# A change to a kernel

A Trainium2 kernel in raw Bass. Each change is traced through the code before it is run; then its result is given, and at the end why.

## The inputs

From the reference program:

~~~python
D_MODEL = 1024
BATCH = 1
SEQ = 1024
DEPTH = 2
N_A_LAYERS = DEPTH // 2
N_B_LAYERS = DEPTH - N_A_LAYERS
POOL_WINDOWS = (2, 4, 8, 16)
N_POOL_GROUPS = len(POOL_WINDOWS)
POOL_GROUP = D_MODEL // N_POOL_GROUPS
HEAD_DIM = 64
N_HEADS = D_MODEL // HEAD_DIM
N_KV_HEADS = 4
GQA_GROUP = N_HEADS // N_KV_HEADS
WINDOW = 128
BLOCK = 128
ROPE_THETA = 10000.0
D_FF = ((8 * D_MODEL + 3 * 256 - 1) // (3 * 256)) * 256
PLE_DIM = 256
RMS_EPS = 1e-6
NEG_INF = -1e30
kernel_name = "yoco_pool_swa_sink_hybrid"
_drawn_inputs = setup_inputs
def setup_inputs(seed: int = 0) -> dict:
    key = jax.random.key(seed)
    ks = jax.random.split(key, 20)
    f32 = jnp.float32
    def nrm(k, shape, fan_in):
        return jax.random.normal(k, shape, f32) * (fan_in ** -0.5)
    def gain(k, shape):
        return 1.0 + 0.05 * jax.random.normal(k, shape, f32)
    return {
        "x": jax.random.normal(ks[0], (BATCH, SEQ, D_MODEL), f32),
        "p": jax.random.normal(ks[1], (DEPTH, BATCH, SEQ, PLE_DIM), f32),
        "mix_pre_g": gain(ks[2], (DEPTH, D_MODEL)),
        "mix_post_g": gain(ks[3], (DEPTH, D_MODEL)),
        "ffn_pre_g": gain(ks[4], (DEPTH, D_MODEL)),
        "ffn_post_g": gain(ks[5], (DEPTH, D_MODEL)),
        "pool_w": nrm(ks[6], (N_A_LAYERS, N_POOL_GROUPS, POOL_GROUP, POOL_GROUP), POOL_GROUP),
        "pool_scale": 1.0 + 0.1 * jax.random.normal(ks[7], (N_A_LAYERS, D_MODEL), f32),
        "kv_norm_g": gain(ks[8], (D_MODEL,)),
        "w_k": nrm(ks[9], (D_MODEL, N_KV_HEADS * HEAD_DIM), D_MODEL),
        "w_v": nrm(ks[10], (D_MODEL, N_KV_HEADS * HEAD_DIM), D_MODEL),
        "w_q": nrm(ks[11], (N_B_LAYERS, D_MODEL, N_HEADS * HEAD_DIM), D_MODEL),
        "w_o": nrm(ks[12], (N_B_LAYERS, N_HEADS * HEAD_DIM, D_MODEL), N_HEADS * HEAD_DIM),
        "sinks": 0.5 * jax.random.normal(ks[13], (N_B_LAYERS, N_HEADS), f32),
        "w_ff_gate": nrm(ks[14], (DEPTH, D_MODEL, D_FF), D_MODEL),
        "w_ff_up": nrm(ks[15], (DEPTH, D_MODEL, D_FF), D_MODEL),
        "w_ff_down": nrm(ks[16], (DEPTH, D_FF, D_MODEL), D_FF),
        "ple_norm_g": gain(ks[17], (DEPTH, D_MODEL)),
        "w_ple_gate": nrm(ks[18], (DEPTH, D_MODEL, D_MODEL), D_MODEL),
        "w_ple_proj": nrm(ks[19], (DEPTH, PLE_DIM, D_MODEL), PLE_DIM),
    }
def setup_inputs(seed=0):
    import zlib
    import numpy as np
    out = dict(_drawn_inputs(seed))
    spreads = {}
    factors = {'sinks': 8.0, 'ple_norm_g': 6.444}
    for name, (base, spread) in spreads.items():
        noise = np.random.default_rng([zlib.crc32(name.encode()), seed]).standard_normal(out[name].shape)
        drawn = base * np.exp(spread * noise) if base else spread * noise
        out[name] = __import__('jax').numpy.asarray(drawn.astype(out[name].dtype))
    for name, factor in factors.items():
        out[name] = (out[name] * factor).astype(out[name].dtype)
    return out
~~~

## The kernel

This version passes the check below. Parts that the changes do not touch are left out, as marked.

~~~python
from contextlib import ExitStack
import numpy as np
import concourse.bass as bass
from concourse import mybir
P = 128
F32 = mybir.dt.float32
F32R = mybir.dt.float32r
BF16 = mybir.dt.bfloat16
ALU = mybir.AluOpType
ACT = mybir.ActivationFunctionType
AX = mybir.AxisListType
D = 1024
SEQ = 1024
TILES = SEQ // P
PAIRS = TILES // 2
KD = D // P
HALF = 512
HEAD = 64
# ... lines 19 to 35 left out
    first, inner, before = [], [], []
# ... lines 37 to 59 left out
def trunk(nc, I, out):
    ctx = ExitStack()
    with ctx:
        credited = []
        def sem(name):
            return ctx.enter_context(nc.semaphore(name))
        def sem_c(name):
            s = sem(name)
# ... lines 68 to 109 left out
        GAIN_VIEWS = region("gain_or_late_activations", D, [("gain", [P, D], F32)], [("act_late", [P, 2, HALF], F32)])
        gain, ACT_LATE = GAIN_VIEWS["gain"], GAIN_VIEWS["act_late"]
        Z = region("Z", 186 * KIB,
# ... lines 113 to 116 left out
                   at(24, ("a11_hi", FORM, F32R), ("a11_lo", FORM, F32R), ("a12_hi", FORM, F32R), ("a12_lo", FORM, F32R),
                      ("m7", [P, HALF], F32), ("d_s4_hi", [P, 2 * P], F32R), ("d_s4_lo", [P, 2 * P], F32R),
                      ("t1_hi", PIECES, F32R), ("t2_hi", PIECES, F32R), ("t3_hi", PIECES, F32R), ("t4_hi", PIECES, F32R),
                      ("wd_hi", [P, 7, HALF], F32R), ("wd_lo", [P, 7, HALF], F32R), ("d_ab_hi", [P, 4, 2 * P], F32R),
# ... lines 121 to 128 left out
                   at(82, ("wd_raw", [P, 7, HALF], F32)), at(158, ("s2_raw", FORM, F32)), at(162, ("a22_raw", FORM, F32)),
# ... lines 130 to 134 left out
                   at(24, ("up0_last", [P, HALF], F32)),
# ... lines 136 to 159 left out
                   at(180, ("post_gain", [P, D], F32)), at(92, ("ple_sig", [P, 2, HALF], F32)),
                   at(180, ("k_rot", [P, KV_HEADS, 2, HEAD], F32), ("rope_a", [P, 256], F32), ("rope_b", [P, 256], F32)),
                   at(180, ("pt1", [P, KD, P], F32)), at(180, ("q_raw", [P, 2, HALF], F32)),
# ... lines 163 to 167 left out
        xt_hi, xt_lo = [DD["xt0_hi"], DD["xt1_hi"]], [DD["xt0_lo"], DD["xt1_lo"]]
# ... lines 169 to 175 left out
        sums = Z["sums"]
        sinks_placed = Z["sinks_placed"]
        recip = Z["recip"]
        ps = ctx.enter_context(nc.psum_tensor("ps", [P, 8, HALF], F32))
# ... lines 180 to 191 left out
        raw_loaded = [sem(f"raw_loaded{i}") for i in range(SLOTS)]
        pool_raw_loaded = [sem(f"pool_raw_loaded{j}") for j in range(2)]
        pool_w_hi, pool_w_ready = sem("pool_weight_hi_done"), sem("pool_weights_ready")
        hi_done = sem("weight_hi_done")
        w_ready = sem("weights_ready")
# ... lines 197 to 208 left out
        def cut_hi(act, base, j, dst, g=0, columns=slice(0, D)):
# ... lines 210 to 216 left out
        def cut_hi_scaled(act, base, j, dst, columns):
# ... lines 218 to 220 left out
            for n, scale in enumerate(columns):
# ... lines 222 to 224 left out
        def cut_lo_scaled(dve, base, j, dst_hi, dst_lo, columns):
            dve.wait_ge(hi_done, base + j + 1)
            width = D // len(columns)
            for n, scale in enumerate(columns):
# ... lines 229 to 236 left out
        consts_loaded = sem("consts_loaded")
        first_consts_loaded = sem("first_consts_loaded")
        pool_consts_loaded = sem("pool_consts_loaded")
        w_pool_scaled = sem("w_pool_scaled")
        x_loaded = [sem(f"x_loaded{t}") for t in range(TILES)]
        gain_loaded = sem("gain_loaded")
        post_gain_loaded = sem("post_gain_loaded")
        consts_set = sem("consts_set")
# ... lines 245 to 260 left out
        pool_gain_loaded = sem("pool_gain_loaded")
        p_loaded = [sem(f"p_loaded{p}") for p in range(2)]
        stored = sem("stored")
# ... lines 264 to 275 left out
        def normed(dve, s, i, p, row=gain, xn=xn):
# ... lines 277 to 284 left out
        def turn(pe, s, i, p):
            pe.wait_ge(s["xn"][p], s.done("xn", i))
            t_banks_read(pe, s, i, p)
            for k in range(KD):
                last = pe.transpose(banks(0)[:, k * P:(k + 1) * P], xn[p][:, k * P:(k + 1) * P], ident[:, :])
            last.then_inc(s["turned"][p], 1)
# ... lines 291 to 299 left out
        def slot_hi(act, s, i, p):
            turned_hi(act, s, i, p, xt_hi[p][:, :, :])
        def slot_lo(dve, s, i, p):
            turned_lo(dve, s, i, p, xt_hi[p][:, :, :], xt_lo[p][:, :, :])
        def staggered(eng, parts, before=(), after=(), head=True, tail=True, unrolled=False):
# ... lines 305 to 447 left out
        gain_columns = {name: [gain[:, 8 * n + k:8 * n + k + 1] for k in range(KD)] for n, name in enumerate(("kv", "q"))}
# ... lines 449 to 502 left out
        DB = {"A11": 0, "S3": 1, "A12": 2, "S4": 3, "S1": 4, "S2": 5, "A22": 6}
# ... lines 504 to 507 left out
        F = {
            "product": sem_c("ffn_product_ready"), "copied": sem_c("ffn_bank_copied"),
            "form_loaded": {n: sem(f"ffn_loaded_{n.lower()}") for n in W_RAW},
            "form_sum": {e: sem_c(f"ffn_form_summed_{e}") for e in ("vector", "pool")},
            "form_hi": sem_c("ffn_form_hi_done"), "form": {e: sem_c(f"ffn_form_ready_{e}") for e in ("vector", "pool")},
            "wd_loaded": [sem(f"ffn_loaded_down{t}") for t in range(2)], "wd_sum": sem("ffn_down_form_summed"),
            "wd_hi": sem("ffn_down_hi_done"), "wd": sem("ffn_down_weights_ready"),
            "t_hi": sem("ffn_x_form_hi_done"), "t": sem("ffn_x_form_ready"),
            "silu": sem_c("ffn_silu_done"),
            "up0": sem_c("ffn_up0_done"), "up1": sem_c("ffn_up1_done"), "act": sem_c("ffn_act_done"),
            "late_sum": sem("ffn_last_form_summed"), "late_form": sem("ffn_last_form_ready"),
            "d_sum": sem("ffn_act_form_summed"), "d_hi": sem("ffn_act_form_hi_done"), "d_form": sem("ffn_act_form_ready"),
            "down": sem("ffn_down_product_ready"), "d_copied": sem("ffn_down_bank_copied"), "summed": sem("ffn_down_summed"),
            "spilled": sem("ffn_spilled"), "back": [sem(f"ffn_back_loaded{j}") for j in range(TILES)],
            "ssum2": sem("ffn_out_ssum"), "mean2": sem("ffn_out_mean"), "rstd2": sem("ffn_out_rstd"),
            "scaled": sem("ffn_out_scaled"),
# ... lines 524 to 610 left out
        def keep_busy(pe, count, bank):
            for _ in range(count):
                pe.matmul(ps[:, bank, 0:P], ident[:, :], ident[:, :], start=True, stop=True)
        def ffn_pe_first(pe, L):
# ... lines 615 to 626 left out
            keep_busy(pe, 12, 3)
# ... lines 628 to 664 left out
        def ffn_pe_down(pe, L, g, h, beside, during=None):
            u, late = half_of(L, g, h), isinstance(g, int) and g == GROUPS - 1 and h == 1
            formed = (F["late_form"], 4 * L) if late else (F["d_form"], 4 * (u - L))
            for name, j, bank in DOWN:
# ... lines 669 to 687 left out
                rows_, b = slice(j * P, (j + 1) * P), DB[name]
                a = [x[:, rows_] for x in (DA_LAST if late else DA)[name]]
# ... lines 690 to 709 left out
        def d_his(act, L, g, h, batches=range(4)):
# ... lines 711 to 735 left out
        def wd_his(act, L, g, batches):
            r = GROUPS * L + g
            for b in batches:
                act.wait_ge(F["wd_sum"], 4 * r + (2, 2, 3, 4)[b])
                slots = slice(2 * b, min(2 * b + 2, 7))
# ... lines 741 to 765 left out
        def ffn_act_first(act, L):
# ... lines 767 to 777 left out
            for m in (3, 2):
                t_hi(m, slice(0, 3))
            fn_raw(act, L, PAIRS - 1, 1)
            for m in (3, 2):
                t_hi(m, slice(3, 4))
            t_hi(1, slice(0, 4))
            form_hi(act, "A22", L, g, t)
            copy_m7(act, L, g, t)
            t_hi(4, slice(0, 4))
# ... lines 787 to 872 left out
        def wd_los(dve, L, g, batches):
            r = GROUPS * L + g
            for b in batches:
                slots = slice(2 * b, min(2 * b + 2, 7))
# ... lines 877 to 910 left out
        def d_sums(eng, L, g, h, forms=range(4)):
# ... lines 912 to 954 left out
        def d_adds(dve, L, g, h, first_group=False, between=None):
            u, bank_of, begun = half_of(L, g, h), {x[:2]: x[2] for x in DOWN}, set()
            for k, (name, j, q, c) in enumerate(ADDS):
                dve.wait_ge(F["down"], nth_down(name, j, u))
                n = 4 * h + 2 * q + j
                dst, src = H[:, n * D + c * HALF:n * D + (c + 1) * HALF], ps[:, bank_of[name, j], :]
# ... lines 961 to 967 left out
        def ffn_dve_first(dve, L):
# ... lines 969 to 981 left out
            t_lo(3, slice(0, 3), 1, last)
            dve.wait_ge(FN["hi"], done(TILES * L + TILES - 1))
            fn_two_forms(dve, L, TILES - 1)
            t_lo(3, slice(3, 4), 3, last + 1).then_inc(F["t"], 1)
# ... lines 986 to 989 left out
            t_lo(2, slice(0, 4), 4, last + 4).then_inc(F["t"], 1)
            if L == 0:
                form_lo(dve, "S1", L, g, t)
            t_lo(1, slice(0, 4), 5, last + 4).then_inc(F["t"], 1)
            form_lo(dve, "A22", L, g, t)
            t_lo(4, slice(0, 4), 6, last + 4).then_inc(F["t"], 1)
# ... lines 996 to 1009 left out
        def ffn_dve_tile(dve, L, g, first_group=False):
            t, p, n, down = 0, preceding(g, 0), following(g, 0), g - 1
            times_up(dve, L, *p, 1)
            d_los(dve, L, down, 0)
            form_lo(dve, "S2", L, g, t)
            if first_group:
                dve.wait_ge(F["spilled"], 16 * TILES * (L + 1))
            d_adds(dve, L, down, 0, first_group)
            d_sums(dve, L, down, 1)
            d_los(dve, L, down, 1)
            d_adds(dve, L, down, 1, first_group)
            up_second_half(dve, L, g, t)
            dve.wait_ge(*ready("S2", L, *n))
            for name in ("A12", "S1"):
                form_lo(dve, name, L, *n)
            up_first_half(dve, L, g, t)
            times_up(dve, L, g, t, 0)
        def ffn_dve_second(dve, L, g):
            t, p, n = 1, (g, 0), following(g, 1)
            wd_sums(dve, L, g)
            times_up(dve, L, *p, 1)
            form_lo(dve, "A22", L, g, t)
            wd_los(dve, L, g, (0, 1))
            form_sum(dve, "S4", L, g, t)
            wd_los(dve, L, g, (2, 3))
            form_lo(dve, "S4", L, g, t)
            if not is_last(g, t):
                form_lo(dve, "A11", L, *n)
                form_sum(dve, "S3", L, *n)
            if is_last(g, t):
                up_first_half(dve, L, g, t)
                times_up(dve, L, g, t, 0)
                d_sums(dve, L, g, 0, (0, 1))
                up_second_half(dve, L, g, t)
                d_sums(dve, L, g, 0, (2, 3))
                return
            up_second_half(dve, L, g, t)
            up_first_half(dve, L, g, t)
            times_up(dve, L, g, t, 0)
            form_sum(dve, "S1", L, *n)
            form_sum(dve, "S2", L, *n)
            form_lo(dve, "S3", L, *n)
            d_sums(dve, L, g, 0)
        def ffn_post_act(act, L, j):
            f, n0 = F, TILES * L
            act.wait_ge(f["summed"], nth_add((9, 11, 7, 10)[j % 4], half_of(L, GROUPS - 1, j // 4)))
            if n0 + j >= 1:
                act.wait_ge(f["mean2"], n0 + j)
            if j == 3:
                act.wait_ge(F["down"], PRODUCTS * (half_of(L, GROUPS, 0) + 1))
            junk = Z["ffn_junk" if j < 3 else "late_junk"]
            act.activation(junk[:, :], H[:, j * D:(j + 1) * D], ACT.Square, scale=D ** -0.5,
                           accum_out=ssum2[0]).then_inc(f["ssum2"], 1)
        def ffn_post_rms(pool, L, j):
            f, n0 = F, TILES * L
            pool.wait_ge(f["ssum2"], n0 + j + 1)
            if n0 + j >= 1:
                pool.wait_ge(f["rstd2"], n0 + j)
            pool.tensor_tensor(mean2[0], ssum2[0], eps, ALU.add).then_inc(f["mean2"], 1)
            pool.wait_ge(f["mean2"], n0 + j + 1)
            if n0 + j >= 1:
                pool.wait_ge(f["scaled"], n0 + j)
            pool.tensor_tensor(rstd2[0], mean2[0], minus_half, ALU.pow).then_inc(f["rstd2"], 1)
        def ffn_post(dve, L, j):
            f, n0 = F, TILES * L
            Hj = H[:, j * D:(j + 1) * D]
            dve.wait_ge(f["rstd2"], n0 + j + 1)
            dve.wait_ge(post_gain_loaded, 16 * POSTG[f"ffn{L}"])
            dve.scalar_tensor_tensor(out=Hj, in0=Hj, scalar=rstd2[0], in1=post_gain[:, :],
                                     op0=ALU.mult, op1=ALU.mult).then_inc(f["scaled"], 1)
            dve.wait_ge(f["back"][j], 16 * (L + 1))
            dve.wait_ge(f["scaled"], n0 + j + 1)
            dve.tensor_tensor(Hj, Hj, Z[f"back{j}"][:, :], ALU.add).then_inc(post_added[L], 1)
        def of_tile(work, L):
            return lambda i, p: work(L, 2 * i + p)
        w_pg = (Z["w_ple_gate_hi"], Z["w_ple_gate_lo"])
        w_pp = (Z["w_ple_proj_hi"], Z["w_ple_proj_lo"])
        pT = [(Z[f"pT{p}_hi"], Z[f"pT{p}_lo"]) for p in range(2)]
        p_raw = [Z[f"p_raw{p}"] for p in range(2)]
        ple_sig = E["ple_sig"]
        G = {
            "gate": [sem_c(f"ple_gate_ready{c}") for c in range(2)],
            "proj": sem_c("ple_proj_ready0"),
# ... lines 1093 to 1098 stand in the diff
            first_tile = isinstance(i, int) and i == 0 and p == 0
            def gate(c, k):
                return product(pe, ps[:, 2 + 2 * p + c, :], [x[p][:, k, :] for x in (xt_hi, xt_lo)],
                               [x[:, k, c * HALF:(c + 1) * HALF] for x in w_pg], k == 0, k == KD - 1)
            if first_tile:
                for k in range(KD):
                    pe.wait_ge(w_ready, BASE[f"ple{L}"] + k + 1)
                    for c in range(2):
                        last = gate(c, k)
                        if k == KD - 1:
                            last.then_inc(g["gate"][c], 1)
                    if k == KD // 2 - 1:
                        turn(pe, s, 0, 1)
            else:
# ... lines 1113 to 1123 stand in the diff
                pe.wait_ge(g["prod"][c], free(t))
                for k in range(2):
                    last = product(pe, ps[:, 6 + c, :], [x[:, k, :] for x in pT[p]],
                                   [x[:, k, c * HALF:(c + 1) * HALF] for x in w_pp], k == 0, k == 1)
                last.then_inc(g["proj"] if c == 0 else s["used"][p], 1)
        def ple_act(act, L, i, p):
            g, t = G, TILES * L + 2 * i + p
            for c in range(2):
                act.wait_ge(g["gate"][c], done(t))
                act.wait_ge(g["prod"][c], free(t))
                act.activation(ple_sig[:, c, :], ps[:, 2 + 2 * p + c, :], ACT.Sigmoid).then_inc(g["sig"][c], 1)
        def ple_dve(dve, L, i, p):
            g, s, t = G, S[f"ple{L}"], TILES * L + 2 * i + p
            dve.wait_ge(ple_added[L], 1 + 2 * (2 * i + p))
            for c in range(2):
                dve.wait_ge(g["sig"][c], done(t))
                if c == 0:
                    dve.wait_ge(g["proj"], done(t))
                else:
                    dve.wait_ge(s["used"][p], s.done("used", i))
                dve.tensor_tensor(tmp[:, c * HALF:(c + 1) * HALF], ps[:, 6 + c, :], ple_sig[:, c, :],
                                  ALU.mult).then_inc(g["prod"][c], 1)
            for c in range(2):
                dve.wait_ge(g["prod"][c], done(t))
                dst = H[:, bass.ds((2 * i + p) * D + c * HALF, HALF)]
                dve.tensor_tensor(dst, dst, tmp[:, c * HALF:(c + 1) * HALF], ALU.add).then_inc(ple_added[L], 1)
        def p_load(sp, L, i, p):
            s = S[f"ple{L}"]
            sp.wait_ge(s["p_lo"][p], s.free("p_lo", i))
            sp.dma_start(p_raw[p][:, :, :], I["pT"][L].rearrange("(k c) t -> c k t", c=P)[:, :, bass.ds((2 * i + p) * P, P)]
                         ).then_inc(p_loaded[p], 16)
        def p_hi(act, L, i, p):
            s = S[f"ple{L}"]
            act.wait_ge(p_loaded[p], 16 * (L * PAIRS + i) + 16)
            act.wait_ge(s["used"][p], s.free("used", i))
            act.activation(pT[p][0][:, :, :], p_raw[p][:, :, :], ACT.Copy).then_inc(s["p_hi"][p], 1)
        def p_lo(dve, L, i, p):
            s = S[f"ple{L}"]
            dve.wait_ge(s["p_hi"][p], s.done("p_hi", i))
            dve.tensor_tensor(pT[p][1][:, :, :], p_raw[p][:, :, :], pT[p][0][:, :, :].bitcast(F32),
                              ALU.subtract).then_inc(s["p_lo"][p], 1)
        w_kv = (B["w_kv_hi"], B["w_kv_lo"])
        k_rot, rope_a, rope_b = E["k_rot"], E["rope_a"], E["rope_b"]
        s_kv = S["kv"]
        k_copied = [sem_c(f"kv_k_copied{p}") for p in range(2)]
        v_copied = sem("v_copied")
        rope_step = sem("rope_step")
        kv_zeroed = sem("kv_zeroed")
        def kv_dst(j):
            k, c = 4 * (j % 2), GROUP * (j // 2)
            return [w[:, k:k + 4, c:c + GROUP] for w in w_kv]
        def kv_columns(j):
            return gain_columns["kv"][4 * (j % 2):4 * (j % 2) + 4]
        def kv_hi(act, i, p):
            if not isinstance(i, int) or i > 0:
                act.wait_ge(turned_moved[p], moved(i))
            slot_hi(act, s_kv, i, p)
        def kv_pe(pe, i, p):
            s = s_kv
            pe.wait_ge(s["lo"][p], s.done("lo", i))
            pe.wait_ge(s["rotated"][p], s.free("rotated", i))
            for k in range(KD):
                last = product(pe, ps[:, 2 + p, :], [x[p][:, k, :] for x in (xt_hi, xt_lo)],
                               [x[:, k, :] for x in w_kv], k == 0, k == KD - 1)
            last.then_inc(s["used"][p], 1)
        def kv_turn(pe, i, p):
            s = s_kv
            pe.wait_ge(s["rotated"][p], s.done("rotated", i))
            pe.wait_ge(k_copied[p], free(i))
            for n in range(KV_HEADS):
                last = pe.transpose(ps[:, 6 + p, n * P:(n + 1) * P], k_rot[:, n, :, :].rearrange("p a b -> p (a b)"),
                                    ident[:, :])
            last.then_inc(s["k_turned"][p], 1)
        def kv_act(act, i, p):
            act.wait_ge(s_kv["k_turned"][p], s_kv.done("k_turned", i))
            act.activation(kT[:, bass.ds(2 * i + p + 1, 1), :, :].rearrange("p a b c -> p (a b c)"),
                           ps[:, 6 + p, :], ACT.Copy).then_inc(k_copied[p], 1)
        def rope(dve, base, src1, src2, c, s, dst1, dst2, ta, tb, bank_read, n=1):
            dve.tensor_tensor(ta, src1, c, ALU.mult).then_inc(rope_step, 1)
            dve.tensor_tensor(tb, src2, s, ALU.mult).then_inc(rope_step, 1)
# ... lines 1204 to 1234 left out
        def q_other(n):
            return tmp[:, (n % 2) * HALF:(n % 2 + 1) * HALF] if n < 12 else H[:, (n % 2) * HALF:(n % 2 + 1) * HALF]
        def q_kept(n):
            return q_raw[:, n % 2, :] if n < 14 else H[:, D + (n % 2) * HALF:D + (n % 2 + 1) * HALF]
# ... lines 1239 to 1268 left out
        def q_times_cos(dve, n):
# ... lines 1270 to 1273 left out
            dve.tensor_tensor(q_bank(n), q_bank(n), turned_cos[:, h * HALF:(h + 1) * HALF], ALU.mult).then_inc(rope_step, 1)
        def q_rotated(dve, n):
            b, h = Q_STEPS[n]
            dve.wait_ge(q_swapped[n % 2], 16 + 64 * (n // 2 + 1))
            dve.tensor_tensor(q_other(n), q_other(n), turned_sin[:, h * HALF:(h + 1) * HALF], ALU.mult).then_inc(rope_step, 1)
# ... lines 1279 to 1300 left out
        sinks_set = sem("sinks_set")
        at_scores, at_neg_max = [sem(f"att_{x}") for x in ("scores", "neg_max")]
        at_probs, at_recip, at_normed = [sem(f"att_{x}") for x in ("probs", "recip", "normed")]
        at_turned, at_pv, at_out = [sem(f"att_{x}") for x in ("p_turned", "pv", "out")]
        at_pt_even, at_pt_odd = [sem(f"att_pt_{x}") for x in ("even", "odd")]
        def scores(pe, n):
# ... lines 1307 to 1310 left out
            for m in range(GQA):
                half = slice(HEAD * (m % 2), HEAD * (m % 2 + 1))
                k = GQA // 2 * g + m // 2
                last = pe.matmul(ps[:, 2 * par + m % 2, (m // 2) * 256:(m // 2 + 1) * 256].rearrange("p (b c) -> p b c", b=2),
                                 qo[half, t, k * P:(k + 1) * P], kT[half, t:t + 2, g, :], start=True, stop=True)
            last.then_inc(at_scores, 1)
        at_selected, at_sink, at_copied = [sem(f"att_{x}") for x in ("selected", "sink_placed", "p_copied")]
        from_before, take_own, above, nothing = [mask[:, k // 2, (k % 2) * P:(k % 2 + 1) * P] for k in range(4)]
# ... lines 1319 to 1354 left out
        def softmax_recip(dve, n):
            gs = slice(GQA * (n % 4), GQA * (n % 4 + 1))
            dve.wait_ge(at_probs, n + 1)
            dve.reciprocal(recip[:, gs], sums[:, gs]).then_inc(at_recip, 1)
        def softmax_norm(pool, n):
            g = n % 4
            gs = slice(GQA * g, GQA * (g + 1))
# ... lines 1362 to 1424 left out
        def o_hi(act, i, p):
# ... lines 1426 to 1429 left out
            act.activation(xt_hi[p][:, :, :].rearrange("p k c -> p (k c)"),
                           qo[:, bass.ds(2 * i + p, 1), :].rearrange("p a b -> p (a b)"), ACT.Copy).then_inc(s_o["hi"][p], 1)
        def o_lo(dve, i, p):
            dve.wait_ge(s_o["hi"][p], s_o.done("hi", i))
            dve.tensor_tensor(xt_lo[p][:, :, :].rearrange("p k c -> p (k c)"),
                              qo[:, bass.ds(2 * i + p, 1), :].rearrange("p a b -> p (a b)"),
                              xt_hi[p][:, :, :].rearrange("p k c -> p (k c)").bitcast(F32), ALU.subtract
# ... lines 1437 to 1446 left out
        def o_product(pe, x, p, c, k):
            return product(pe, ps[:, 2 + 2 * p + c, :], [y[:, k, :] for y in x],
                           [y[:, k, c * HALF:(c + 1) * HALF] for y in w_o], k == 0, k == KD - 1)
# ... lines 1450 to 1459 left out
        def o_pe(pe, i, p):
# ... lines 1461 to 1464 left out
            for c in range(2):
                for k in range(KD):
                    last = o_product(pe, (xt_hi[p], xt_lo[p]), p, c, k)
# ... lines 1468 to 1472 left out
        def _(sp):
# ... lines 1474 to 1554 left out
            def turned_out(t):
                i, p = t // 2, t % 2
                sp.wait_ge(S["kv"]["lo"][p], S["kv"].done("lo", i))
                for x, dst in zip((xt_hi, xt_lo), x_turned):
# ... lines 1559 to 1667 left out
        def _(act):
# ... lines 1669 to 1690 left out
            def ffn(L):
# ... lines 1692 to 1700 left out
                def gate_cut(k):
                    cut_hi(act, BASE[f"ple{L}"], k, w_pg[0][:, k, :])
# ... lines 1703 to 1762 left out
            def kv_cuts(i, p):
                n = 2 * i + p
                if n == 0:
                    cut_hi(act, BASE["mask"], 0, mask[:, 0, :], columns=slice(0, 2 * P))
# ... lines 1767 to 1818 left out
        def _(dve):
# ... lines 1820 to 1850 left out
            def ffn(L):
# ... lines 1852 to 1866 left out
                def gate_cut(k):
                    cut_lo(dve, BASE[f"ple{L}"], k, *[w[:, k, :] for w in w_pg])
# ... lines 1869 to 1953 left out
            def o_cut_lo_half(k, c):
                columns = slice(c * HALF, (c + 1) * HALF)
# ... lines 1956 to 1985 left out
        def _(pe):
            pe.wait_ge(first_consts_loaded, 16)
            def pool_products(i, p):
# ... lines 1989 to 1992 left out
                for g in range(len(WINDOWS)):
                    for k in range(2):
                        last = product(pe, banks(2 + 2 * p)[:, g * GROUP:(g + 1) * GROUP],
                                       [x[p][:, 2 * g + k, :] for x in (xt_hi, xt_lo)],
# ... lines 1997 to 2001 left out
            def ffn(L):
# ... lines 2003 to 2011 left out
                ffn_pe_down(pe, L, last, 1, (last, 1),
                            lambda name, j: turn(pe, S[f"ple{L}"], 0, 0) if (name, j) == ("S1", 1) else None)
                keep_busy(pe, 10, 2)
                pe.wait_ge(F["summed"], SUMMED * (half_of(L, GROUPS, 0) + 1))
            def turned(s):
                return lambda i, p: turn(pe, s, i, p)
# ... lines 2018 to 2059 left out
    I = {}
    for name, a in arrays.items():
        I[name] = nc.dram_tensor(f"in_{name}", a.shape, _mybir.dt.from_np(a.dtype), kind="ExternalInput").ap()
# ... lines 2063 to 2066 left out
~~~

## The check

Each version is built for the chip and then run in the instruction-level simulator with its race detector on. The run must end, and the outputs must be finite and agree with the reference within bounds. A version can fail by a data race, a semaphore race, a deadlock, NaN or inf, wrong values, a read of memory that it has not written, or a refusal by the build. The simulator fills memory that was never written with NaN and refuses most reads of bytes that still belong to an earlier tile. The race detector takes semaphore waits and drains, with what follows from them, as order. Queue order serves between TensorE's matmuls and transposes, except in the row-tile case below; on another engine it does not order a compute instruction's write after an earlier compute instruction's read, whatever the distance. It also counts as data races, when nothing orders them, two engines on one PSUM bank and 32-partition quadrant, reads included; two matmuls from different row tiles of one tiling mode into one bank and quadrant; and two Pool instructions in which different Q7 cores both read or both write the same 16 partitions, the cores being counted from each operand's start partition. A wait on an engine's compute instruction covers its earlier compute instructions. Most reads of SBUF or PSUM bytes last written under another tensor's name are refused, padding included.

## Change 1, to the kernel above

~~~diff
--- before.py
+++ after.py
@@ -1093,6 +1093,16 @@
             "sig": [sem_c(f"ple_sigmoid_done{c}") for c in range(2)],
             "prod": [sem_c(f"ple_gated{c}") for c in range(2)],
         }
+        def gate_rows(pe, p, upper, begin):
+            last = [None, None]
+            for k in range(KD):
+                for n, (a, b) in enumerate(((0, 0), (0, 1), (1, 0))):
+                    for c in range(2):
+                        rows_ = slice(64 * upper[c], 64 * upper[c] + 64)
+                        x, w = (xt_hi, xt_lo)[a][p], w_pg[b]
+                        last[c] = pe.matmul(ps[:, 2 + 2 * p + c, :], x[rows_, k, :], w[rows_, k, c * HALF:(c + 1) * HALF],
+                                            start=begin and k == 0 and n == 0, stop=not begin and k == KD - 1 and n == 2)
+            return last
         def ple_pe(pe, L, i, p):
             g, s, t = G, S[f"ple{L}"], TILES * L + 2 * i + p
             pe.wait_ge(s["lo"][p], s.done("lo", i))
@@ -1113,11 +1123,13 @@
                 for c in range(2):
                     if not isinstance(i, int) or i > 0:
                         pe.wait_ge(g["sig"][c], free(t - 1))
-                    for k in range(KD):
-                        last = gate(c, k)
+                gate_rows(pe, p, (0, 1), True)
+                if 2 * i + p + 1 < TILES:
+                    turn(pe, s, i + (p + 1) // 2, 1 - p)
+                else:
+                    keep_busy(pe, 1, 0)
+                for c, last in enumerate(gate_rows(pe, p, (1, 0), False)):
                     last.then_inc(g["gate"][c], 1)
-                    if c == 0 and 2 * i + p + 1 < TILES:
-                        turn(pe, s, i + (p + 1) // 2, 1 - p)
             pe.wait_ge(s["p_lo"][p], s.done("p_lo", i))
             pe.wait_ge(w_ready, BASE[f"ple{L}"] + 10)
             for c in range(2):
~~~

### Trace

1. The diff, in order.
   - Hunk 1 adds `gate_rows(pe, p, upper, begin)`. It issues 8 × 3 × 2 = 48 matmuls of 64 contraction rows. They read `xt_hi`/`xt_lo`[p] and `w_pg`, and write banks `2 + 2*p + c`.
   - Hunk 2, in the non-first-tile branch of `ple_pe`: both `g["sig"][c]` waits now come before any gate matmul. Next come `gate_rows(pe, p, (0, 1), True)`, then `turn` or `keep_busy(pe, 1, 0)`, then `gate_rows(pe, p, (1, 0), False)`, with one increment on `g["gate"][c]` for each c.

2. Coverage of the contraction.
   - For c=0 the first call takes `upper[0]=0`, rows 0-63, and the second takes rows 64-127.
   - For c=1 the first call takes rows 64-127 and the second takes rows 0-63.
   - Each call runs all k=0..7 and the pairs (hi,hi), (hi,lo), (lo,hi). In `x, w = (xt_hi, xt_lo)[a][p], w_pg[b]`, a picks the activation half and b the weight half.
   - The lo·lo term is absent. The body of `product` is left out, so its exact terms are not printed, but three terms of a hi/lo split keep all but the smallest part. Every row of every k is used once per term, so the sum is complete.

3. Shapes and legality.
   - The stationary operand is `x[rows_, k, :]`, [64, 128]. The moving operand is `w[rows_, k, c*512:(c+1)*512]`, [64, 512]. The output is [128, 512] fp32, exactly one 2 KiB bank.
   - Both operands start at the same partition, 0 or 64. The Trainium skill on TensorE lets the row position be 0/32/64/96 and ties it to the operands' start. `scores` also multiplies with halves at `HEAD * (m % 2)`.
   - Both names are bytes the old `gate` read, under the same tensors, after `s["lo"][p]`. The gate weights were waited for in the first tile through `BASE + k + 1`, k up to 7. No new unwritten read appears.

4. Accumulation flags, tile 1 (i=0, p=1).
   - Bank 4 gets start=True at k=0, n=0, c=0. Bank 5 gets it at k=0, n=0, c=1.
   - Each start clears its own bank over all four quadrants, since M=128. The other 23 matmuls per bank in phase one and all 24 in phase two have start=False and add.
   - Stop is True only at k=7, n=2 of phase two.
   - Between the phases, `turn` writes `banks(0)`, columns 0 to 1023, which are banks 0 and 1. `keep_busy(pe, 1, 0)` starts in bank 0. Neither clears bits in banks 2 to 5, so the partial sums survive.

5. Do two row tiles meet in one bank within a phase?
   - Phase one: row tile 0 writes bank 2+2p, row tile 64 writes bank 3+2p.
   - Phase two: row tile 64 writes bank 2+2p, row tile 0 writes bank 3+2p.
   - Inside either phase the banks are disjoint, so the concurrent row tiles never share a bank and quadrant.

6. Do they meet across the phases?
   - Bank 2+2p is written by row tile 0 in phase one and by row tile 64 in phase two. These are different row tiles of one tiling mode, the case for which queue order does not serve and the PSUM page of the Trainium skill warns of a collision.
   - What stands between them? For tiles 1 to 6 it is `turn`, with eight transposes of `xn[p][:, k*P:(k+1)*P]` over all 128 partitions. For tile 7, 2·3+1+1 = 8 is not below `TILES`, so `keep_busy` issues one matmul with `ident[:, :]` on both sides, also over 128 rows.
   - A full-height instruction belongs to no single row tile. Queue order serves from phase one's tiles to it, and from it to phase two's tiles. By that chain bank 2+2p is ordered, and bank 3+2p likewise. Both branches supply the link, so no tile lacks it. The suspicion closes, resting on this transitivity.

7. Across tiles.
   - After phase two come the projection matmuls into banks 6 and 7, over full-height `pT` and `w_pp`. They separate phase two of tile t from phase one of tile t+1, which also uses the other pair of banks.
   - Tile 2 reuses banks 2 and 3 from tile 0. ACT must have read them: `g["sig"][c]` is waited at `free(t - 1)` for both c before the first write. Tile 1 skips this, as its predecessor did. Its banks 4 and 5 were not used earlier in this stage.

8. Does each increment cover all writes to its bank?
   - `last[0]` is the k=7, n=2 matmul of row tile 64 into bank 2+2p. Its earlier matmuls are in the same row tile, and phase one's row tile 0 lies behind the full-height instruction. `last[1]` is symmetric.
   - When ACT reads bank 2+2p after gate[0], the only gate write of this tile that may still run is to bank 3+2p. Each gate semaphore still rises once per tile.
   - `s["used"][p]` rides on the c=1 projection, a full-height matmul after both row tiles, so it still covers their reads of `xt_hi[p]` and `xt_lo[p]`.

9. Does moving `turn` ahead of gate[0] close a wait cycle?
   - `turn` for t+1 waits for xn of t+1 and for its banks to have been read.
   - `ple_act` is one run: sig[0], then sig[1]. `ple_dve` is likewise one run over both halves. In the old order gate[1] already followed `turn`, so anything on ACT or DVE needed for xn(t+1) stands outside the tail of those runs.
   - Could xn(t+1) need sig[0](t) or prod[0](t)? Those gate tile t's columns of H, while tile t+1 normalises its own columns. On the printed lines no edge runs back.
   - The earlier sig[1] wait concerns tile t-2, whose sigmoids need gates already issued and, through `g["prod"][c]`, the product of tile t-3, which is earlier work too. No cycle.
   - Indices: tile 1 calls `turn(s, 1, 0)`, tile 2 `turn(s, 1, 1)`, tile 6 `turn(s, 3, 1)`. These are the same as before.

10. The new write to bank 0 at tile 7.
   - Readers of bank 0 are the hi and lo moves of tile 7's transposes. `pe.wait_ge(s["lo"][p], s.done("lo", i))` at the top of `ple_pe` waits for the DVE part, which follows the ACT part by the hi/lo pattern.
   - Would a next stage's transpose already be in bank 0? The stage order on PE is left out, so this cannot be shown; the printed lines show no such early transpose. A later transpose is on the same queue and overwrites.

11. Forecast. No certain fault was found. The riskiest access is phase two writing bank 2+2p from the other row tile. It is closed by the full-height `turn` or `keep_busy(pe, 1, 0)` between the phases. What remains is whether that chain counts as order and the unprinted stage boundary. The version is expected to pass.

Verdict before the run: it passes the check (chance of passing: 77 in 100).

### Result

The version failed with a data race.

~~~text
PsumBankConflict: PSUM bank conflict (core 0): PE WRITE(ps) and the earlier PE WRITE(ps) both use PSUM bank 4, partitions 0-31, and nothing orders them: the earlier instruction is PE instruction #3308 and engine PE is only synchronized with PE instructions through #3225. PSUM collision: two Tensor Engine matmuls from different row tiles (stationary operands at SBUF partitions 0 and 64, tiling mode 64x128) write the same PSUM bank quadrant (partitions 0-127 and 0-127) without ordering. The PE array runs different row tiles of one tiling mode concurrently; on trn2 this is NRT error 1004 (PSUM_COLLISION) at 4 or more fp32 columns per matmul and silently wrong sums at 1-2 columns.
Prior Instruction I-8434 :  PE Matmult out=[dt.float32@ps_set+2048:[[4096, 128], [1, 512]]] in=[dt.float32r@w_ple_gate_hi_set+7168:[[8192, 64], [1, 512]], dt.float32r@xt1_lo_set+896:[[1024, 64], [1, 128]]] start_tensor_calc=False stop_tensor_calc=False tile_size=(64, 128) tile_position=(0, 0) 
Current Instruction I-8446 :  PE Matmult out=[dt.float32@ps_set+2048:[[4096, 128], [1, 512]]] in=[dt.float32r@w_ple_gate_hi_set+524288:[[8192, 64], [1, 512]], dt.float32r@xt1_hi_set+65536:[[1024, 64], [1, 128]]] start_tensor_calc=False stop_tensor_calc=False tile_size=(64, 128) tile_position=(64, 0) 
~~~

## Trying a fix

The message names two matmuls into bank 4, so p=1 and c=0. The earlier one, #3308 (I-8434), is phase one's k=7, n=2 matmul on rows 0-63. The current one, I-8446, opens phase two at k=0 on rows 64-127. PE is synchronized with itself only through #3225. The line `gate_rows(pe, p, (1, 0), False)` swaps the row tiles over the banks. Step 6 saw the pair but let the full-height `turn` or `keep_busy` order it; queue order across row tiles does not chain that way. Bank 5 has the same swap, and so does every tile that takes this branch. A repair can put a completion wait or an explicit drain between the phases. An increment on phase one's last matmul covers all 48, and a wait after `turn` also serves tile 7, which has no `turn`.

~~~diff
--- before.py
+++ after.py
@@ -1093,4 +1093,5 @@
             "sig": [sem_c(f"ple_sigmoid_done{c}") for c in range(2)],
             "prod": [sem_c(f"ple_gated{c}") for c in range(2)],
+            "rows": sem("ple_gate_rows_done"),
         }
         def gate_rows(pe, p, upper, begin):
@@ -1124,9 +1125,10 @@
                     if not isinstance(i, int) or i > 0:
                         pe.wait_ge(g["sig"][c], free(t - 1))
-                gate_rows(pe, p, (0, 1), True)
+                gate_rows(pe, p, (0, 1), True)[1].then_inc(g["rows"], 1)
                 if 2 * i + p + 1 < TILES:
                     turn(pe, s, i + (p + 1) // 2, 1 - p)
                 else:
                     keep_busy(pe, 1, 0)
+                pe.wait_ge(g["rows"], (TILES - 1) * L + 2 * i + p)
                 for c, last in enumerate(gate_rows(pe, p, (1, 0), False)):
                     last.then_inc(g["gate"][c], 1)
~~~

The wait orders all of phase one before phase two in both banks. The first tile skips this branch, so each layer adds seven increments: tile 1 of layer 0 waits for 1, tile 7 for 7, and tile 1 of layer 1 for 8. The increment precedes its own wait on PE, so no deadlock arises. New risks are one more semaphore beside an unprinted total, and a later conflict that the first one hid, such as the bank 0 write at tile 7. Both seem small. Chance of passing: 82 in 100.

The patched version failed with a data race.

~~~text
PsumBankConflict: PSUM bank conflict (core 0): PE WRITE(ps) and the earlier Activation READ(ps) both use PSUM bank 0, partitions 0-31, and nothing orders them: the earlier instruction is Activation instruction #640 and engine PE is only synchronized with Activation instructions through #629. Two engines may not access one 2048-byte PSUM bank within the same 32-partition quadrant at the same time, reads included and whether or not their bytes overlap (here partitions 0-127 on Activation and 0-127 on PE): the bank is one single-ported RAM per partition and the hardware does not arbitrate. On trn2 the NEFF runs to completion and NRT reports TRAINIUM_NC_ERROR_TYPE_PSUM_COLLISION (NRT_EXEC_COMPLETED_WITH_ERR, code 1004), a colliding read can return corrupted data and a colliding Activation or DVE write is mostly dropped; measured for every pairing of a PE write, an Activation read or write and a DVE read or write in one block, clean across quadrants and across banks. Order the two with a semaphore wait, or put them on different banks. (neuron-cc's scheduler fences such pairs, in a pass co
~~~

### A second try, on top of the first

The row-tile conflict in bank 4 is gone; a fault that it hid now shows. PE writes bank 0 while Activation instruction #640, a reader of that bank, is ordered only through #629. The message is cut before its instruction lines. Its PE write is likely `keep_busy(pe, 1, 0)`, the one bank 0 write the change added, reached at tile 7. The wait on `s["lo"][p]` covers tile 7's own bank 0 readers by the hi/lo pattern. A following stage's transpose has then likely been queued ahead of this call, and Activation copies it out of bank 0; the stage order is left out, and step 10 named this gap. The matmul was there to link the phases. The wait on `g["rows"]` now does that alone, so the write should go; a wait before it would not protect data already turned there.

~~~diff
--- before.py
+++ after.py
@@ -1128,6 +1128,4 @@
                 if 2 * i + p + 1 < TILES:
                     turn(pe, s, i + (p + 1) // 2, 1 - p)
-                else:
-                    keep_busy(pe, 1, 0)
                 pe.wait_ge(g["rows"], (TILES - 1) * L + 2 * i + p)
                 for c, last in enumerate(gate_rows(pe, p, (1, 0), False)):
~~~

Without `keep_busy(pe, 1, 0)` the branch writes bank 0 only through `turn`, for the same tiles as before the change. Tile 7 still has its phases ordered, since the increment rides on phase one's last matmul and the wait for 7 per layer stands before phase two. No count changes. The remaining risk is that the cut message meant an earlier `turn`, whose place moved ahead of the gate increments, or that a later fault is still hidden. Chance of passing: 86 in 100.

The patched version passed the check.

The run confirms both cures: the wait on `g["rows"]` orders the phases, and without `keep_busy(pe, 1, 0)` the bank 0 conflict is gone; the patched version was not run on a chip. Phase two can no longer overlap phase one, and tile 7 has no TensorE work between them. That a following stage's transpose was already queued stays a guess at left-out lines. The second try went too far in saying that a wait before the matmul would not protect turned data: a wait for every reader of that data would have ordered the write after them. Removing a write that nothing needs is the smaller cure.

## Why change 1 failed

Queue order does not serve between matmuls from different row tiles of one tiling mode into one bank and quadrant; that is in the check's text, and the PSUM page of the Trainium skill leaves synchronization between row tiles to software. Before the change, full-height `gate` products filled these banks, so no row tiles met.

The second rule is that two engines may not use one PSUM bank and quadrant unordered, reads included. A dummy matmul is a write like any other. Before the change tile 7 issued no `turn` and so wrote nothing to bank 0. The pass after removing `keep_busy(pe, 1, 0)` alone bears out that it was the unordered writer; which stage's read it met rests on left-out lines.

Chip harm from the first pair is unclear. The skill measures overlapping row tiles colliding, but also says that matmuls start and complete in program order; here eight full-height transposes, or one full-height matmul at tile 7, stood between the two phases. For an Activation read overlapping a TensorE write in one bank and quadrant it measures a collision error and mostly wrong data read.

The trace in hindsight. Step 6 found the exact pair and closed it wrongly: "Queue order serves from phase one's tiles to it, and from it to phase two's tiles." It assumed that a full-height instruction passes order on between two row tiles. The diff showed no `then_inc` on the first `gate_rows` call, and no wait between the phases on any later TensorE completion, such as the `s["turned"]` increment inside `turn`.

Step 8 reused that link for phase one's row tile 0; its conclusion about the increments still holds, because a wait on an engine's compute instruction covers its earlier compute instructions. Step 7 offered the projection matmuls as a separator, the same weak argument. What orders a bank's reuse is the `g["sig"][c]` wait, which follows ACT's read after `g["gate"][c]`, together with the alternate bank pair.

Step 10 asked the right question about bank 0 and left it open. It named a next stage's transpose that might already be in bank 0, but looked for no wait on that transpose's readers. The second run showed a reader of bank 0 that no wait before the dummy matmul covers. Step 11 named both doubts and still forecast a pass. The coverage, flags and same-phase bank checks in steps 2, 4 and 5 hold.

To carry over. When a change lets two row tiles accumulate into one PSUM bank in turn, look for a wait, direct or through another engine, that covers the completion of the first row tile's last matmul; an increment on that matmul or on a later TensorE instruction can serve, and so can a drain. Full-height TensorE work between them did not count as order in this check. Treat a dummy matmul as a write, and find what orders it after every reader of its bank.
